# A change to a kernel

A Trainium2 kernel in raw Bass. Each change is traced through the code before it is run; then its result is given, and at the end why.

## The inputs

From the reference program:

~~~python
D_MODEL = 2048
BATCH = 1
SEQ = 256
DEPTH = 2
MEM_TOKENS = 256
EPS = 1e-6
ROPE_THETA = 10000.0
Q_BLOCK = 128
MLA_HEADS = D_MODEL // 256
QK_NOPE_DIM = 128
QK_ROPE_DIM = 64
QK_HEAD_DIM = QK_NOPE_DIM + QK_ROPE_DIM
V_HEAD_DIM = 128
Q_LORA_RANK = D_MODEL // 4
KV_LORA_RANK = D_MODEL // 8
MLA_WIDTH = MLA_HEADS * V_HEAD_DIM
CONV_WIDTH = D_MODEL // 4
CONV_K = 3
MEM_HEADS = 4
MEM_HEAD_DIM = D_MODEL // 16
MEM_WIDTH = MEM_HEADS * MEM_HEAD_DIM
MIX_WIDTH = MLA_WIDTH + CONV_WIDTH + MEM_WIDTH
IN_SPLITS = (Q_LORA_RANK, KV_LORA_RANK, QK_ROPE_DIM, CONV_WIDTH, CONV_WIDTH, CONV_WIDTH, MEM_WIDTH, MIX_WIDTH)
IN_COLS = Q_LORA_RANK + KV_LORA_RANK + QK_ROPE_DIM + 3 * CONV_WIDTH + MEM_WIDTH + MIX_WIDTH
DEPTH_2 = 1
GRID_W = 64
CTX_LEN = 256
N_MIXERS = 3
N_MOD = 6
MLP_HIDDEN = 4 * D_MODEL
NORM_EPS = 1e-6
FNET_GROUPS = 8
FNET_GROUP_DIM = D_MODEL // FNET_GROUPS
HGRN_EXPAND = 128
HGRN_HEADS = D_MODEL // HGRN_EXPAND
HGRN_DK = HGRN_EXPAND
HGRN_CHUNK = 16
def setup_inputs(seed=0):
    out = dict(first_inputs(seed))
    for name, value in second_inputs(seed + 1).items():
        if name != "x":
            out[name + "_2"] = value
    return out
def setup_inputs(seed=0):
    import zlib
    import numpy as np
    out = dict(_drawn_inputs(seed))
    spreads = {}
    factors = {'q_norm_g': 8.0, 'kv_norm_g': 8.0, 'mem_norm_g': 8.0, 'b_mod_2': 6.4, 'norm_g_2': 4.31}
    for name, (base, spread) in spreads.items():
        noise = np.random.default_rng([zlib.crc32(name.encode()), seed]).standard_normal(out[name].shape)
        drawn = base * np.exp(spread * noise) if base else spread * noise
        out[name] = __import__('jax').numpy.asarray(drawn.astype(out[name].dtype))
    for name, factor in factors.items():
        out[name] = (out[name] * factor).astype(out[name].dtype)
    return out
~~~

## The kernel

This version passes the check below. Parts that the changes do not touch are left out, as marked.

~~~python
from contextlib import ExitStack
import concourse.bass as bass
from concourse import mybir
F32 = mybir.dt.float32
F32R = mybir.dt.float32r
I32 = mybir.dt.int32
BF16 = mybir.dt.bfloat16
ALU = mybir.AluOpType
ACT = mybir.ActivationFunctionType
AX_X = mybir.AxisListType.X
P = 128
D = 2048
SEQ = 256
MT = SEQ // P
KT = D // P
DEPTH = 2
HEADS, NOPE, ROPE, VD = 8, 128, 64, 128
QHEAD = NOPE + ROPE
QL, KVL = 512, 256
QLT, KVT = QL // P, KVL // P
CW = 512
CT = CW // P
MH = 4
MIX = HEADS * VD + CW + MH * P
FF = 4 * D
EPS = 1e-6
NMOD = 6
MODCOLS = NMOD * D
C_Q = 0
C_KV = C_Q + QL
C_GB = C_KV + KVL + ROPE
C_GC = C_GB + CW
C_XIN = C_GC + CW
C_QM = C_XIN + CW
C_GATE = C_QM + MH * P
UNITW = 2048
RAW = 4
HIR = 4
CREDIT = 8
AHEAD = 3
LO_POOL = 4
GROUPS = (
# ... lines 43 to 48 left out
NG = len(GROUPS)
UNIT_AT = [sum(g[3] for g in GROUPS[:i]) for i in range(NG + 1)]
LU = UNIT_AT[-1]
LH = 2 * LU
H_AT = [2 * u for u in UNIT_AT]
G_OF = {name: i for i, name in reversed(list(enumerate(g[0] for g in GROUPS)))}
assert LU % RAW == 0 and LH % HIR == 0 and NG % 2 == 1
def acc_of(g):
    return (g + 1) % 2
def group_of(s):
    return max(g for g in range(NG) if H_AT[g] <= s)
ACT_READS = [0, 0] + [g for g in range(1, NG) if GROUPS[g][0] not in ("xin", "gb")]
DVE_READS = [g for g in range(NG) if GROUPS[g][0] in ("uq", "xin", "gb", "gate", "wo")]
ACC_CREDIT = 2
MK_END = H_AT[1] - 2
READS_ACT, READS_DVE = len(ACT_READS), len(DVE_READS)
MU = 96
MCH = MU // 8
MRING = 3
MOD_LEAD = 4
def mod_unit(s):
    return MOD_AT.index(s) if s in MOD_AT else None
GATE_PART = (2, 0, 1, 3)
QK_AT = [59 + 3 * h for h in range(HEADS)] + [84 + 3 * h for h in range(MH)]
NH = HEADS + MH
PT_LAG, PV_LAG = 4, 6
SUM_LAG, ROT_LAG, ROW_LAG, HI_LAG = 2, 4, 7, 8
C_CONV = 2 * KT + QLT + KVT
G_CONST = C_CONV + 3 * CT + 10
MOD_AT = [s for s in range(H_AT[1], LH) if not H_AT[G_OF["uq"]] <= s < H_AT[G_OF["xin"]] + 2][:MU]
X_AT = 0
X_T_AT = 8
LAT_AT = (H_AT[G_OF["gc"] - 1], H_AT[G_OF["gc"]] + 1)
M3_BUSY = [q + PV_LAG for q in QK_AT] + [LAT_AT[1] + ROW_LAG]
MOD_T_AT = [min(t for t in range(MOD_AT[8 * c + 7] + 4, LH + 1) if t - 1 not in M3_BUSY) for c in range(MCH)]
MEM_AT = {f: 4 * (f // 4 - 1) + f % 4 // 2 for f in range(4, KT)}
MEM_HEAD = {f: LH - 10 + 2 * f for f in range(4)}
ENDED = {H_AT[g + 1]: g for g in range(NG)}
PI = 3.1415925
INV_TURN = 0.15915494309189535
ROUNDER = 12582912.0
TURN_PARTS = (6.28125, 0.001934051513671875, 1.255422830581665e-06, 2.430840251310684e-10)
def half_of(s):
    g = GROUPS[group_of(s)]
    return g[2] * g[4] // 2
def build_program(nc, x, memt, positions, small, w_in, w_uq, w_ukv, w_mk, w_mv, w_o, post_g,
                  consts, rope_c, dft, cvec, bmod, ng2, w_mod, w_fnet, w_mlp_in, w_mlp_out, out):
    scratch = nc.dram_tensor("mod_rows", [2 * KT, P], F32).ap()
    ctx = ExitStack()
    with ctx:
        origin = nc.sbuf_base + (-nc.sbuf_base) % 64
        def at(name, shape, kb, dt=F32):
            return nc.alloc_sbuf_tensor_at(name, shape, dt, offset=origin + int(kb * 1024))
        def sem(name):
            return ctx.enter_context(nc.semaphore(name))
# ... lines 104 to 110 left out
        X = at("X", [P, MT, D], 112)
        A = 128
# ... lines 113 to 116 left out
        prob = at("prob", [P, 2, MT, SEQ], A)
        probT = at("probT", [P, MT, SEQ], A + 4)
        U = at("U", [P, CT, SEQ + 2], A + 6)
# ... lines 120 to 122 left out
        O = at("O", [P, KT, SEQ], A + 12)
# ... lines 124 to 126 left out
        V = at("V", [P, MT, HEADS * VD], A + 41)
# ... lines 128 to 134 left out
        rot = at("rot", [P, MT, P], A + 59)
        rawlat = at("rawlat", [P, QLT + KVT, SEQ], A + 32)
        sqlat = at("sqlat", [P, QLT + KVT, SEQ], A + 41)
        memx = at("memx", [P, KT, SEQ], A + 12)
        msq = at("msq", [P, KT, SEQ], 32)
        diag = at("diag", [P, MT, P], A + 12)
        csx = at("csx", [P, MT, 2 * SEQ], A + 14)
        otok = at("otok", [P, MT, D], A + 12)
# ... lines 143 to 146 left out
        AB = at("AB", [P, KT, SEQ], 32)
# ... lines 148 to 159 left out
        ones = at("ones", [P, 8], m + 0.5)
        gs = at("gs", [P, G_CONST], m + 0.5625)
        modT = at("modT", [P, NMOD * KT], m + 0.8125)
        ngs = at("ngs", [P, 4 * KT], m + 1.1875)
        R = at("R", [P, 2 * KT], m + 1.4375)
# ... lines 165 to 169 left out
        sc = at("sc", [P, 64], m + 1.96875)
        SS, MS, RS = 0, 4, 8
        LS, LM, LR = 12, 16, 20
        NM, RSUM, RINV = 24, 28, 32
        PS = 36
        OS, OM, OR = 44, 46, 48
        POW, EPSC, MX = 50, 52, 54
        assert origin + (m + 2.25) * 1024 <= nc.sbuf_top
        acc = [ctx.enter_context(nc.psum_tensor(f"acc{i}", [P, 1024], F32)) for i in range(2)]
        M = [ctx.enter_context(nc.psum_tensor(f"M{i}", [P, 512], F32)) for i in range(4)]
        MODCOL = 480
        raw_in = [sem(f"raw_in{i}") for i in range(RAW)]
        hi_ready, lo_ready = sem("hi_ready"), sem("lo_ready")
        half_used = sem("half_used")
        acc_act, acc_dve = sem("acc_act"), sem("acc_dve")
# ... lines 185 to 190 left out
        tables_ready = sem("tables_ready")
        lo_pool = sem("lo_pool")
        sq_step, pool_step = sem("sq_step"), sem("pool_step")
        mem_sq, mem_sum, mem_ss, mem_rstd, mem_rot, mem_T, mem_row, mem_xn, mem_hi, mem_lo = map(sem, (
            "mem_sq", "mem_sum", "mem_ss", "mem_rstd", "mem_rot", "mem_T", "mem_row", "mem_xn", "mem_hi", "mem_lo"))
        x_ss, x_rstd, x_diag, x_T, x_hi, x_lo = map(sem, ("x_ss", "x_rstd", "x_diag", "x_T", "x_hi", "x_lo"))
        residual_done = sem("residual_done")
        LN = ("raw", "sq", "sum", "ss", "rstd", "rot", "row", "val", "hi", "lo")
# ... lines 199 to 201 left out
        S_ready, mx_ready, nm_ready, exp_ready, inv_ready, P_ready, PT_done, PT_out, PV_done, o_out = map(sem, (
            "S_ready", "mx_ready", "nm_ready", "exp_ready", "inv_ready", "P_ready", "PT_done", "PT_out", "PV_done", "o_out"))
        g_tanh, g_step, y_val, y_hi, y_lo = map(sem, ("g_tanh", "g_step", "y_val", "y_hi", "y_lo"))
        row_sq, o_ss, o_rstd, x_new, zero_set = map(sem, ("row_sq", "o_ss", "o_rstd", "x_new", "zero_set"))
        mod_in = [sem(f"mod_in{i}") for i in range(MRING)]
        mod_used, mod_step, mod_T, mod_out = map(sem, ("mod_used", "mod_step", "mod_T", "mod_out"))
        r_ready, r_T, rows_ready, rows_out = map(sem, ("r_ready", "r_T", "rows_ready", "rows_out"))
        row_in = [sem(f"row_in{i}") for i in range(2)]
        csx_ready, ab_ps, ab_out, ab_val, f_ps, f_pq, f_mix, f_hi, f_lo = map(sem, (
# ... lines 211 to 215 left out
        FN_H, ML_H = DEPTH * LH, DEPTH * LH + 32
# ... lines 217 to 220 left out
        def load_unit(sp, base, u, dst, src):
            sp.wait_ge(half_used, base + 2 * (u - RAW) + 2 + CREDIT)
            sp.dma_start(dst, src).then_inc(raw_in[u % RAW], 16)
        def weight_rows(w, k0, nk, c0, n):
            return w[k0 * P:(k0 + nk) * P, c0:c0 + n].rearrange("(k p) n -> p k n", p=P)
        def slot(u, nk, n):
            return raw[u % RAW][:, 0:nk * n].rearrange("p (k n) -> p k n", k=nk)
        def split_hi(act, base, s, n):
            u = s // 2
            act.wait_ge(raw_in[u % RAW], 2 * base + 16 * (u // RAW + 1))
            act.wait_ge(half_used, base + s - HIR + 1 + CREDIT)
            nc.scalar.activation(whi[s % HIR][:, 0:n], raw[u % RAW][:, (s % 2) * n:(s % 2) * n + n],
                                 ACT.Copy).then_inc(hi_ready, 1)
        def split_lo(engine, unit, base, s, n, done):
            u = s // 2
            engine.wait_ge(hi_ready, base + s + 1)
            part = slice((s % 2) * n, (s % 2) * n + n)
            unit.tensor_tensor(wlo[u % RAW][:, part], raw[u % RAW][:, part],
                               whi[s % HIR][:, 0:n].bitcast(F32), ALU.subtract).then_inc(done, 1)
        def of_pool(s):
            return s % LO_POOL == LO_POOL - 1
        def mm(o, a, b, start, stop):
            return nc.tensor.matmul(o, a, b, start=start, stop=stop, skip_group_check=True)
        def halves(s, width, nk):
            n = nk * width
            hi = whi[s % HIR][:, 0:n].rearrange("p (k n) -> p k n", n=width)
            lo = wlo[s // 2 % RAW][:, (s % 2) * n:(s % 2) * n + n].rearrange("p (k n) -> p k n", n=width)
            return hi, lo
        def fm_half(s, ps, act_in, cols, k0, nk, first, last, width):
            hi, lo = halves(s, width, nk)
            ah, al = act_in
            for kk in range(nk):
                k = k0 + kk
                for t, col in enumerate(cols):
                    o = ps[:, t * SEQ:(t + 1) * SEQ]
                    mm(o, col(hi[:, kk, :]), ah[:, k, :], first and kk == 0 and t % 2 == 0, False)
                    mm(o, col(hi[:, kk, :]), al[:, k, :], False, False)
                    w = mm(o, col(lo[:, kk, :]), ah[:, k, :], False, last and kk == nk - 1)
            return w
        def tm_half(s, ps, act_in, k0, nk, first, last, width):
            hi, lo = halves(s, width, nk)
            ah, al = act_in
            for kk in range(nk):
                k = k0 + kk
                for t in range(MT):
                    o = ps[:, t * width:(t + 1) * width]
                    tok = slice(t * P, (t + 1) * P)
                    mm(o, ah[:, k, tok], hi[:, kk, :], first and kk == 0, False)
                    mm(o, ah[:, k, tok], lo[:, kk, :], False, False)
                    w = mm(o, al[:, k, tok], hi[:, kk, :], False, last and kk == nk - 1)
            return w
        def ukv_half(s, ps, k, first, last):
            hi, lo = halves(s, 512, 1)
            fm_half(s, ps, (kvh, kvl), [lambda w: w[:, 0:NOPE], lambda w: w[:, 256:256 + NOPE]], k, 1, first, last, 512)
            def vcols(w):
                return w[:, 0, :].rearrange("p (h c) -> p h c", h=2)[:, :, NOPE:NOPE + VD]
            for t in range(MT):
                o = ps[:, 512 + t * SEQ:512 + (t + 1) * SEQ].rearrange("p (h c) -> p h c", h=2)
                tok = slice(t * P, (t + 1) * P)
                mm(o, kvh[:, k, tok], vcols(hi), first and t == 0, False)
                mm(o, kvh[:, k, tok], vcols(lo), False, False)
                w = mm(o, kvl[:, k, tok], vcols(hi), False, last)
            return w
        four = [lambda w, t=t: w[:, t * P:(t + 1) * P] for t in range(4)]
        def normed_T(f):
            for t in range(MT):
                w = mm(M[f % 4][:, t * P:(t + 1) * P], X[:, t, f * P:(f + 1) * P], diag[:, t, :], t == 0, t == MT - 1)
            return w
        block = ctx.enter_context(nc.Block())
        @block.sync
        def _(sp):
# ... lines 292 to 294 left out
            with sp.Fori(0, DEPTH) as l:
                def load_mem(b):
                    sp.dma_start(memr[:, b % 2, :, :], memt[4 * b:4 * b + 4].rearrange("k p n -> p k n")).then_inc(memr_in[b % 2], 16)
                def of_layer(w):
                    return w[bass.ds(l, 1)].rearrange("a k n -> (a k) n")
                w_mod_l = w_mod.rearrange("k (l n) -> l k n", l=DEPTH)[bass.ds(l, 1)].rearrange("a k n -> (a k) n")
                def load_mods(u):
                    for s in (2 * u - MOD_LEAD, 2 * u - MOD_LEAD + 1):
                        j = mod_unit(s)
                        if j is not None:
                            sp.wait_ge(mod_used, l * MU + j + 1)
                            sp.dma_start(modw[j % MRING][:, :].rearrange("p (k n) -> p k n", k=2),
                                         weight_rows(w_mod_l, 2 * (j % 8), 2, 512 * (j // 8), 512)).then_inc(mod_in[j % MRING], 16)
# ... lines 308 to 312 left out
                for g, (name, kind, width, units, nk) in enumerate(GROUPS):
                    w, c0 = src[name]
                    for i in range(units):
                        u = UNIT_AT[g] + i
                        if kind == "MEM":
                            load_unit(sp, l * LH, u, slot(u, nk, width), weight_rows(mem_w[i % 2], i // 2 * nk, nk, 0, width))
                            for b in (2, 3):
                                if u == 2 * b - 2:
                                    sp.wait_ge(mem_lo, l * KT + 4 * (b - 1))
                                    load_mem(b)
                            load_mods(u)
# ... lines 324 to 329 left out
                    if g == G_OF["wo"] - 1:
                        sp.wait_ge(o_out, l * NH + NH)
                        sp.wait_ge(conv_step, 12 * l + 12)
                        sp.dma_start(gs[:, :], small[bass.ds(l + 1, 1), :, :].rearrange("a p n -> p (a n)")).then_inc(small_in, 16)
                        sp.dma_start(post[:, :], post_g[bass.ds(l, 1), :].partition_broadcast(P)).then_inc(post_in, 16)
                    if g == G_OF["wo"]:
                        sp.wait_ge(y_lo, l * 4 + 4)
                        load_mem(0)
                        load_mem(1)
            for i in range(4):
                load_unit(sp, FN_H, i, slot(i, 4, 512), weight_rows(w_fnet, 4 * i, 4, 0, 512))
            sp.wait_ge(mod_used, DEPTH * MU + MRING)
            sp.dma_start(cs[:, :, :], dft.rearrange("(t p) n -> p t n", p=P)).then_inc(dft_in, 16)
            sp.wait_ge(rows_ready, 1)
# ... lines 344 to 366 left out
        def _(pool):
            nc.gpsimd.memset(ones[:, :], 1.0).then_inc(ones_set, 1)
            nc.gpsimd.memset(sc[:, POW:POW + 2], -0.5).then_inc(pow_set, 1)
            nc.gpsimd.memset(sc[:, EPSC:EPSC + 2], EPS).then_inc(pow_set, 1)
            pool.wait_ge(pow_set, 2)
            def rstd(s0, m0, r0, step, done):
                nc.gpsimd.tensor_tensor(sc[:, m0:m0 + 2], sc[:, s0:s0 + 2], sc[:, EPSC:EPSC + 2], ALU.add).then_inc(pool_step, 1)
                pool.wait_ge(pool_step, step)
                nc.gpsimd.tensor_tensor(sc[:, r0:r0 + 2], sc[:, m0:m0 + 2], sc[:, POW:POW + 2], ALU.pow).then_inc(done, 1)
            pool.wait_ge(mem_ss, 1)
            rstd(SS, MS, RS, 1, mem_rstd)
            pool.wait_ge(mem_row, 1)
            for f in range(8):
                nc.gpsimd.tensor_tensor(memr[:, f // 4, f % 4, :], memx[:, f, :], mrow[:, :], ALU.mult).then_inc(mem_xn, 1)
            with pool.Fori(0, DEPTH) as l:
                def norm_mem(b, n):
                    pool.wait_ge(memr_in[b % 2], 32 * l + 16 * n)
                    for i in range(4):
                        own = memr[:, b % 2, i, :]
                        nc.gpsimd.tensor_tensor(own, own, mrow[:, :], ALU.mult).then_inc(mem_xn, 1)
# ... lines 387 to 421 left out
        def _(act):
            def squares(src, c, at_step, done, ready=None, ready_at=0):
                for t in range(MT):
                    act.wait_ge(sq_step, at_step + t + 1)
                    if ready is not None:
                        act.wait_ge(ready, ready_at + t + 1)
                    w = nc.scalar.activation(junk[:, :], src[:, t, :], ACT.Square, scale=D ** -0.5, accum_out=sc[:, c + t:c + t + 1])
                    w.then_inc(sq_step, 1)
                act.wait_ge(sq_step, at_step + MT + 1)
                act.sem_inc(done, 1)
            def flat(ap):
                return ap.rearrange("p h n -> p (h n)")
            def row_squares(a, n):
                for t in range(MT):
                    q = junk[:, t * 512 + 1024 * (n % 2):(t + 1) * 512 + 1024 * (n % 2)]
                    w = nc.scalar.activation(q, a[:, t * 512:(t + 1) * 512], ACT.Square, scale=D ** -0.5,
                                             accum_out=sc[:, PS + 4 * t + n:PS + 4 * t + n + 1])
                    w.then_inc(row_sq, 1)
            def round_mem(base, of_layer, f):
                act.wait_ge(mem_xn, of_layer + f + 1)
                if f >= 8:
                    act.wait_ge(half_used, base + 4 * (f // 4 - 2) + 3 + f % 4 // 2 + CREDIT)
                nc.scalar.activation(memh[:, f % 8, :], memr[:, f // 4 % 2, f % 4, :], ACT.Copy,
                                     scale=gs[:, KT + f:KT + f + 1]).then_inc(mem_hi, 1)
# ... lines 446 to 448 left out
            act.dma_start(cv[:, 0:KT], cvec).then_inc(c_in, 16)
            act.dma_start(modT[:, :], bmod).then_inc(vec_in, 16)
            act.dma_start(ngs[:, :], ng2).then_inc(vec_in, 16)
            act.sem_inc(sq_step, 1)
# ... lines 453 to 455 left out
            act.wait_ge(c_in, 16)
            nc.scalar.activation(cv[:, KT:2 * KT], cv[:, 0:KT], ACT.Exp, scale=-1.0).then_inc(c_exp, 1)
            for b in range(4):
                act.wait_ge(mem_in[b], 16)
                four_tiles = slice(4 * b, 4 * b + 4)
                nc.scalar.activation(flat(msq[:, four_tiles, :]), flat(memx[:, four_tiles, :]), ACT.Square).then_inc(mem_sq, 1)
            act.dma_start(X[:, :, :], x.rearrange("(t p) d -> p t d", p=P)).then_inc(x_in, 16)
            act.wait_ge(mem_T, 1)
            nc.scalar.activation(mrow[:, :], M[1][:, 0:SEQ], ACT.Copy).then_inc(mem_row, 1)
            act.wait_ge(small_in, 16)
            act.sem_inc(acc_act, ACC_CREDIT)
            for s in range(AHEAD):
                split_hi(act, 0, s, 1024)
            for f in range(4):
                round_mem(0, 0, f)
            with act.Fori(0, DEPTH) as l:
                base = l * LH
                for s in range(LH + 1):
                    if s < LH:
                        split_hi(act, base, s + AHEAD, half_of((s + AHEAD) % LH))
                    for f in MEM_AT:
                        if s == MEM_AT[f]:
                            round_mem(base, l * KT, f)
                    for f in MEM_HEAD:
# ... lines 480 to 484 left out
                    if X_T_AT <= s < X_T_AT + KT // 2:
                        for f in (2 * (s - X_T_AT), 2 * (s - X_T_AT) + 1):
                            act.wait_ge(x_T, l * KT + f + 1)
                            nc.scalar.activation(Hhi[:, f, :], M[f % 4][:, 0:SEQ], ACT.Copy,
                                                 scale=gs[:, f:f + 1]).then_inc(x_hi, 1)
                    for w, nt in ((0, QLT), (1, KVT)):
                        if s == LAT_AT[w] + HI_LAG:
# ... lines 492 to 544 left out
                    for i in range(4):
                        if s == H_AT[G_OF["gate"] + i + 1] + 2:
                            act.wait_ge(y_val, l * 4 + i + 1)
                            part = GATE_PART[i]
                            nc.scalar.activation(Yhi[:, 4 * part:4 * part + 4, :], gate[:, :, :], ACT.Copy).then_inc(y_hi, 1)
                    for h in range(NH):
                        b = h % 2
                        if s == QK_AT[h]:
                            act.wait_ge(nm_ready, l * NH + h + 1)
                            scale = float(QHEAD if h < HEADS else P) ** -0.5
                            for t in range(MT):
                                w = nc.scalar.activation(prob[:, b, t, :], M[b][:, t * SEQ:(t + 1) * SEQ], ACT.Exp, scale=scale,
                                                         bias=sc[:, NM + 2 * b + t:NM + 2 * b + t + 1],
                                                         accum_out=sc[:, RSUM + 2 * b + t:RSUM + 2 * b + t + 1])
                            w.then_inc(exp_ready, 1)
                        if s == QK_AT[h] + 1:
                            act.wait_ge(inv_ready, l * NH + h + 1)
                            for t in range(MT):
                                w = nc.scalar.activation(prob[:, b, t, :], prob[:, b, t, :], ACT.Copy,
                                                         scale=sc[:, RINV + 2 * b + t:RINV + 2 * b + t + 1])
                            w.then_inc(P_ready, 1)
                        if s == QK_AT[h] + PT_LAG:
                            act.wait_ge(PT_done, l * NH + h + 1)
                            nc.scalar.activation(flat(probT[:, :, :]), M[2][:, :], ACT.Copy).then_inc(PT_out, 1)
                        if s == QK_AT[h] + PV_LAG:
                            act.wait_ge(PV_done, l * NH + h + 1)
                            nc.scalar.activation(O[:, h if h < HEADS else h + CT, :], M[3][:, 0:SEQ], ACT.Copy).then_inc(o_out, 1)
            act.wait_ge(r_T, 1)
            nc.scalar.activation(rows[:, :], M[0][0:2 * KT, 0:P], ACT.Copy).then_inc(rows_ready, 1)
            act.wait_ge(rows_out, 16)
            squares(X, SS + 2, DEPTH * 2, x_ss, x_new, DEPTH * 2)
# ... lines 576 to 601 left out
            def mlp_round(q, ahead):
                base = ML_H + 64 * q
                for s in range(64):
                    if s + AHEAD < ahead:
                        split_hi(act, base, s + AHEAD, 1024)
                    if s in (8, 16, 24, 32):
                        j = s // 8 - 1
                        act.wait_ge(half_used, base + s + CREDIT)
                        nc.scalar.activation(flat(rel[:, :, :]), acc[j % 2][:, :], ACT.Relu).then_inc(m_rel, 1)
                        act.wait_ge(m_sq, 4 * q + j + 1)
                        nc.scalar.activation(Yhi[:, 4 * j:4 * j + 4, :], sqr[:, :, :], ACT.Copy).then_inc(m_hi, 1)
# ... lines 613 to 618 left out
        def _(dve):
            def flat(ap):
                return ap.rearrange("p h n -> p (h n)")
            def tt(o, a, b, op):
                return nc.vector.tensor_tensor(o, a, b, op)
            def step(ins, n):
                ins.then_inc(rope_step, 1)
                dve.wait_ge(rope_step, n)
# ... lines 627 to 634 left out
            step(nc.vector.tensor_scalar(sinT[:, :], sinT[:, :], -PI, PI, ALU.max, ALU.min), n)
            nc.vector.tensor_scalar(cosT[:, :], sinT[:, :], 0.5, None, ALU.mult).then_inc(ang_ready, 1)
            dve.wait_ge(sin_ready, 2)
            nc.vector.tensor_scalar(sinT[:, :], swap[:, :], ropev[:, 1:2], None, ALU.mult)
# ... lines 639 to 641 left out
            step(nc.vector.tensor_scalar(cv[:, KT:2 * KT], cv[:, KT:2 * KT], 1.0, None, ALU.add), n + 3)
            step(nc.vector.reciprocal(cv[:, 2 * KT:], cv[:, KT:2 * KT]), n + 4)
            step(tt(cv[:, 2 * KT:], cv[:, 2 * KT:], cv[:, 0:KT], ALU.mult), n + 5)
            dve.wait_ge(mem_sum, 1)
            nc.vector.tensor_scalar(sc[:, SS:SS + 2], M[0][:, 0:2], 1.0 / D, None, ALU.mult).then_inc(mem_ss, 1)
            dve.wait_ge(mem_rstd, 1)
            dve.wait_ge(ident_in, 16)
            for t in range(MT):
                w = nc.vector.tensor_scalar(rot[:, t, :], ident[:, :], 0.0, sc[:, RS + t:RS + t + 1], ALU.mult, ALU.add)
            w.then_inc(mem_rot, 1)
            dve.sem_inc(mod_used, MRING)
            dve.sem_inc(acc_dve, ACC_CREDIT)
            for s in range(AHEAD):
                split_lo(dve, nc.vector, 0, s, 1024, lo_ready)
            def residual(src, n):
                for t in range(MT):
                    nc.vector.scalar_tensor_tensor(X[:, t, :], src[t], sc[:, OR + t:OR + t + 1], X[:, t, :],
                                                   ALU.mult, ALU.add).then_inc(x_new, 1)
                for t in range(MT):
                    dve.wait_ge(x_new, 2 * n + t + 1)
                    dve.sem_inc(residual_done, 1)
            def x_diagonal():
                for t in range(MT):
                    w = nc.vector.tensor_scalar(diag[:, t, :], ident[:, :], sc[:, RS + 2 + t:RS + 3 + t], None, ALU.mult)
                w.then_inc(x_diag, 1)
            rows_of = [otok[:, t, :] for t in range(MT)]
            def scaled_rows(a, gain, n):
                for t in range(MT):
                    w = tt(otok[:, t, n * 512:(n + 1) * 512], a[:, t * 512:(t + 1) * 512], gain[:, n * 512:(n + 1) * 512], ALU.mult)
                return w
            def row_sums():
                return nc.vector.tensor_reduce(sc[:, OS:OS + 2], sc[:, PS:PS + 8].rearrange("p (t n) -> p t n", t=MT), AX_X, ALU.add)
            def mem_rest(of_layer, f):
                dve.wait_ge(mem_hi, of_layer + f + 1)
                nc.vector.scalar_tensor_tensor(meml[:, f % 8, :], memr[:, f // 4 % 2, f % 4, :], gs[:, KT + f:KT + f + 1],
                                               memh[:, f % 8, :].bitcast(F32), ALU.mult, ALU.subtract).then_inc(mem_lo, 1)
            for f in range(4):
                mem_rest(0, f)
            nc.vector.memset(sc[:, PS:PS + 8], 0.0).then_inc(zero_set, 1)
            dve.wait_ge(mem_xn, 8)
            nc.vector.memset(otok[:, :, :], 0.0).then_inc(zero_set, 1)
            dve.wait_ge(zero_set, 2)
            dve.wait_ge(vec_in, 32)
            dve.wait_ge(x_in, 16)
            with dve.Fori(0, DEPTH) as l:
                base = l * LH
                dve.wait_ge(acc_act, l * READS_ACT + ACC_CREDIT)
                row_sums().then_inc(o_ss, 1)
                for s in range(LH + 1):
                    if s < LH and not of_pool(s + AHEAD):
                        split_lo(dve, nc.vector, base, s + AHEAD, half_of((s + AHEAD) % LH), lo_ready)
                    if s == X_AT:
                        dve.wait_ge(o_rstd, l + 1)
                        dve.wait_ge(acc_dve, l * READS_DVE + ACC_CREDIT)
                        residual(rows_of, l)
                    for f in MEM_AT:
# ... lines 698 to 702 left out
                    if s == X_AT + 5:
                        dve.wait_ge(x_rstd, l + 1)
                        x_diagonal()
                    if s in MOD_T_AT:
                        c = MOD_T_AT.index(s)
                        dve.wait_ge(mod_T, l * MCH + c + 1)
                        cols = modT[:, bass.ds(l * 4 * MCH + 4 * c, 4)]
                        tt(cols, M[3][:, MODCOL:MODCOL + 4], cols, ALU.add).then_inc(mod_out, 1)
                    if X_T_AT <= s < X_T_AT + KT // 2:
                        for f in (2 * (s - X_T_AT), 2 * (s - X_T_AT) + 1):
                            dve.wait_ge(x_hi, l * KT + f + 1)
# ... lines 714 to 716 left out
                    if j is not None:
                        c = j // 8
                        dve.wait_ge(mod_in[j % MRING], MU // MRING * 16 * l + 16 * (j // MRING + 1))
                        if j % 8 == 0 and c >= 2:
                            dve.wait_ge(mod_T, l * MCH + c - 1)
                        for kk in range(2):
                            k = 2 * (j % 8) + kk
# ... lines 724 to 802 left out
                    for i in range(4):
# ... lines 804 to 807 left out
                        if s == e:
                            dve.wait_ge(g_tanh, n)
                            nc.vector.scalar_tensor_tensor(flat(gate[:, :, :]), flat(gate[:, :, :]), 1.0,
                                                           acc[acc_of(G_OF["gate"] + i)][:, :], ALU.add, ALU.mult).then_inc(acc_dve, 1)
                        if s == e + 1:
                            dve.wait_ge(acc_dve, l * READS_DVE + 7 + i + ACC_CREDIT)
                            dve.wait_ge(o_out, l * NH + sum(q + PV_LAG <= e for q in QK_AT))
                            nc.vector.scalar_tensor_tensor(flat(gate[:, :, :]), flat(gate[:, :, :]), 0.5, flat(O[:, own, :]),
                                                           ALU.mult, ALU.mult).then_inc(y_val, 1)
                        if s == e + 2:
                            dve.wait_ge(y_hi, n)
                            tt(Ylo[:, own, :], gate[:, :, :], Yhi[:, own, :].bitcast(F32), ALU.subtract).then_inc(y_lo, 1)
                    if name == "wo":
                        dve.wait_ge(acc_act, l * READS_ACT + sum(r <= g for r in ACT_READS) + ACC_CREDIT)
                        dve.wait_ge(post_in, 16 * l + 16)
                        scaled_rows(a, post, g - G_OF[name]).then_inc(acc_dve, 1)
                    for h in range(NH):
                        b = h % 2
                        n = l * NH + h + 1
                        if s == QK_AT[h]:
                            dve.wait_ge(S_ready, n)
                            nc.vector.tensor_reduce(sc[:, MX + 2 * b:MX + 2 * b + 2], M[b][:, :].rearrange("p (t n) -> p t n", t=MT),
                                                    AX_X, ALU.max).then_inc(mx_ready, 1)
                            dve.wait_ge(mx_ready, n)
                            nc.vector.tensor_scalar(sc[:, NM + 2 * b:NM + 2 * b + 2], sc[:, MX + 2 * b:MX + 2 * b + 2],
                                                    -float(QHEAD if h < HEADS else P) ** -0.5, None, ALU.mult).then_inc(nm_ready, 1)
                            dve.wait_ge(exp_ready, n)
                            nc.vector.reciprocal(sc[:, RINV + 2 * b:RINV + 2 * b + 2], sc[:, RSUM + 2 * b:RSUM + 2 * b + 2]).then_inc(inv_ready, 1)
            dve.wait_ge(acc_act, ACT0)
            row_sums().then_inc(o_ss, 1)
            dve.wait_ge(mod_out, DEPTH * MCH)
            def mod(i):
                return modT[:, i * KT:(i + 1) * KT]
            def ng(i):
                return ngs[:, i * KT:(i + 1) * KT]
            tt(R[:, 0:KT], mod(2), ng(1), ALU.mult)
            tt(R[:, KT:], mod(5), ng(3), ALU.mult).then_inc(r_ready, 1)
            nc.vector.scalar_tensor_tensor(A1[:, :], mod(1), 1.0, ng(0), ALU.add, ALU.mult)
            nc.vector.tensor_scalar(S1[:, :], mod(0), float(SEQ), None, ALU.mult)
# ... lines 847 to 917 left out
            dve.wait_ge(acc_dve, DVE1 + 16)
            tt(fin[0][:, :], otok[:, 0, :], rowb[1][:, :], ALU.mult).then_inc(fin_dve, 1)
            dve.wait_ge(fin_dve, 1)
            dve.wait_ge(fin_pool, 1)
# ... lines 922 to 924 left out
        def _(pe):
            pe.sem_inc(half_used, CREDIT)
            pe.wait_ge(ident_in, 16)
            pe.wait_ge(ones_set, 1)
            for k in range(KT):
                if k % 4 == 0:
                    pe.wait_ge(mem_sq, k // 4 + 1)
                for t in range(MT):
                    i = mm(M[0][:, t:t + 1], msq[:, k, t * P:(t + 1) * P], ones[:, 0:1], k == 0 and t == 0, k == KT - 1)
            i.then_inc(mem_sum, 1)
            pe.wait_ge(mem_rot, 1)
            for t in range(MT):
                i = nc.tensor.transpose(M[1][:, t * P:(t + 1) * P], rot[:, t, :], ident[:, :])
            i.then_inc(mem_T, 1)
            with pe.Fori(0, DEPTH) as l:
                base = l * LH
                def mod_sums_read(s):
                    c = sum(t <= s for t in MOD_T_AT)
                    if c:
                        pe.wait_ge(mod_out, l * MCH + c)
                def wait_lo(s):
                    if of_pool(s):
                        pe.wait_ge(lo_pool, l * (LH // LO_POOL) + s // LO_POOL + 1)
                    else:
                        pe.wait_ge(lo_ready, l * (LH - LH // LO_POOL) + s + 1 - (s + 1) // LO_POOL)
# ... lines 950 to 1137 left out
def kernel(**inputs):
# ... lines 1139 to 1142 left out
    def fm(v):
        return np.ascontiguousarray(np.moveaxis(v.reshape(*v.shape[:-1], -1, P), -1, -2))
# ... lines 1145 to 1150 left out
    sign = np.tile(np.repeat(np.array([-1.0, 1.0], np.float32), half), 2)
    rope_c = np.stack([np.tile(freq, P // half), sign], axis=1).astype(np.float32)
# ... lines 1153 to 1168 left out
    aps = {k: nc.dram_tensor(f"in_{k}", v.shape, mybir.dt.from_np(v.dtype), kind="ExternalInput").ap() for k, v in arrays.items()}
    out = nc.dram_tensor("out_0", [SEQ, D], F32, kind="ExternalOutput").ap()
# ... lines 1171 to 1174 left out
~~~

## The check

Each version is built for the chip and then run in the instruction-level simulator with its race detector on. The run must end, and the outputs must be finite and agree with the reference within bounds. A version can fail by a data race, a semaphore race, a deadlock, NaN or inf, wrong values, a read of memory that it has not written, or a refusal by the build. The simulator fills memory that was never written with NaN and refuses most reads of bytes that still belong to an earlier tile.

## Change 1, to the kernel above

~~~diff
--- before.py
+++ after.py
@@ -80,7 +80,7 @@
 X_T_AT = 8
 LAT_AT = (H_AT[G_OF["gc"] - 1], H_AT[G_OF["gc"]] + 1)
 M3_BUSY = [q + PV_LAG for q in QK_AT] + [LAT_AT[1] + ROW_LAG]
-MOD_T_AT = [min(t for t in range(MOD_AT[8 * c + 7] + 4, LH + 1) if t - 1 not in M3_BUSY) for c in range(MCH)]
+MOD_T_AT = [min(t for t in range(MOD_AT[8 * c + 7] + 6, LH) if t - 1 not in M3_BUSY) for c in range(MCH)]
 MEM_AT = {f: 4 * (f // 4 - 1) + f % 4 // 2 for f in range(4, KT)}
 MEM_HEAD = {f: LH - 10 + 2 * f for f in range(4)}
 ENDED = {H_AT[g + 1]: g for g in range(NG)}
@@ -135,7 +135,7 @@
         rot = at("rot", [P, MT, P], A + 59)
         rawlat = at("rawlat", [P, QLT + KVT, SEQ], A + 32)
         sqlat = at("sqlat", [P, QLT + KVT, SEQ], A + 41)
-        memx = at("memx", [P, KT, SEQ], A + 12)
+        memx = at("memx", [P, KT, SEQ], 48)
         msq = at("msq", [P, KT, SEQ], 32)
         diag = at("diag", [P, MT, P], A + 12)
         csx = at("csx", [P, MT, 2 * SEQ], A + 14)
@@ -174,7 +174,8 @@
         PS = 36
         OS, OM, OR = 44, 46, 48
         POW, EPSC, MX = 50, 52, 54
-        assert origin + (m + 2.25) * 1024 <= nc.sbuf_top
+        modS = at("modS", [P, 4 * MCH], m + 2.25)
+        assert origin + (m + 2.4375) * 1024 <= nc.sbuf_top
         acc = [ctx.enter_context(nc.psum_tensor(f"acc{i}", [P, 1024], F32)) for i in range(2)]
         M = [ctx.enter_context(nc.psum_tensor(f"M{i}", [P, 512], F32)) for i in range(4)]
         MODCOL = 480
@@ -191,8 +192,8 @@
         tables_ready = sem("tables_ready")
         lo_pool = sem("lo_pool")
         sq_step, pool_step = sem("sq_step"), sem("pool_step")
-        mem_sq, mem_sum, mem_ss, mem_rstd, mem_rot, mem_T, mem_row, mem_xn, mem_hi, mem_lo = map(sem, (
-            "mem_sq", "mem_sum", "mem_ss", "mem_rstd", "mem_rot", "mem_T", "mem_row", "mem_xn", "mem_hi", "mem_lo"))
+        mem_sq, mem_add, mem_sum, mem_ss, mem_rstd, mem_rot, mem_T, mem_row, mem_xn, mem_hi, mem_lo = map(sem, (
+            "mem_sq", "mem_add", "mem_sum", "mem_ss", "mem_rstd", "mem_rot", "mem_T", "mem_row", "mem_xn", "mem_hi", "mem_lo"))
         x_ss, x_rstd, x_diag, x_T, x_hi, x_lo = map(sem, ("x_ss", "x_rstd", "x_diag", "x_T", "x_hi", "x_lo"))
         residual_done = sem("residual_done")
         LN = ("raw", "sq", "sum", "ss", "rstd", "rot", "row", "val", "hi", "lo")
@@ -204,7 +205,7 @@
         g_tanh, g_step, y_val, y_hi, y_lo = map(sem, ("g_tanh", "g_step", "y_val", "y_hi", "y_lo"))
         row_sq, o_ss, o_rstd, x_new, zero_set = map(sem, ("row_sq", "o_ss", "o_rstd", "x_new", "zero_set"))
         mod_in = [sem(f"mod_in{i}") for i in range(MRING)]
-        mod_used, mod_step, mod_T, mod_out = map(sem, ("mod_used", "mod_step", "mod_T", "mod_out"))
+        mod_used, mod_step, mod_T, mod_out, mod_done = map(sem, ("mod_used", "mod_step", "mod_T", "mod_out", "mod_done"))
         r_ready, r_T, rows_ready, rows_out = map(sem, ("r_ready", "r_T", "rows_ready", "rows_out"))
         row_in = [sem(f"row_in{i}") for i in range(2)]
         csx_ready, ab_ps, ab_out, ab_val, f_ps, f_pq, f_mix, f_hi, f_lo = map(sem, (
@@ -332,7 +333,7 @@
                         sp.wait_ge(conv_step, 12 * l + 12)
                         sp.dma_start(gs[:, :], small[bass.ds(l + 1, 1), :, :].rearrange("a p n -> p (a n)")).then_inc(small_in, 16)
                         sp.dma_start(post[:, :], post_g[bass.ds(l, 1), :].partition_broadcast(P)).then_inc(post_in, 16)
-                    if g == G_OF["wo"]:
+                    if g == G_OF["wo"] + 1:
                         sp.wait_ge(y_lo, l * 4 + 4)
                         load_mem(0)
                         load_mem(1)
@@ -368,6 +369,7 @@
             nc.gpsimd.memset(ones[:, :], 1.0).then_inc(ones_set, 1)
             nc.gpsimd.memset(sc[:, POW:POW + 2], -0.5).then_inc(pow_set, 1)
             nc.gpsimd.memset(sc[:, EPSC:EPSC + 2], EPS).then_inc(pow_set, 1)
+            nc.gpsimd.memset(otok[:, :, :], 0.0).then_inc(zero_set, 1)
             pool.wait_ge(pow_set, 2)
             def rstd(s0, m0, r0, step, done):
                 nc.gpsimd.tensor_tensor(sc[:, m0:m0 + 2], sc[:, s0:s0 + 2], sc[:, EPSC:EPSC + 2], ALU.add).then_inc(pool_step, 1)
@@ -460,12 +462,12 @@
                 four_tiles = slice(4 * b, 4 * b + 4)
                 nc.scalar.activation(flat(msq[:, four_tiles, :]), flat(memx[:, four_tiles, :]), ACT.Square).then_inc(mem_sq, 1)
             act.dma_start(X[:, :, :], x.rearrange("(t p) d -> p t d", p=P)).then_inc(x_in, 16)
+            act.sem_inc(acc_act, ACC_CREDIT)
+            for s in range(AHEAD):
+                split_hi(act, 0, s, 1024)
             act.wait_ge(mem_T, 1)
             nc.scalar.activation(mrow[:, :], M[1][:, 0:SEQ], ACT.Copy).then_inc(mem_row, 1)
             act.wait_ge(small_in, 16)
-            act.sem_inc(acc_act, ACC_CREDIT)
-            for s in range(AHEAD):
-                split_hi(act, 0, s, 1024)
             for f in range(4):
                 round_mem(0, 0, f)
             with act.Fori(0, DEPTH) as l:
@@ -473,6 +475,28 @@
                 for s in range(LH + 1):
                     if s < LH:
                         split_hi(act, base, s + AHEAD, half_of((s + AHEAD) % LH))
+                    for h in range(NH):
+                        b = h % 2
+                        if s == QK_AT[h]:
+                            act.wait_ge(nm_ready, l * NH + h + 1)
+                            scale = float(QHEAD if h < HEADS else P) ** -0.5
+                            for t in range(MT):
+                                w = nc.scalar.activation(prob[:, b, t, :], M[b][:, t * SEQ:(t + 1) * SEQ], ACT.Exp, scale=scale,
+                                                         bias=sc[:, NM + 2 * b + t:NM + 2 * b + t + 1],
+                                                         accum_out=sc[:, RSUM + 2 * b + t:RSUM + 2 * b + t + 1])
+                            w.then_inc(exp_ready, 1)
+                        if s == QK_AT[h] + PT_LAG:
+                            act.wait_ge(PT_done, l * NH + h + 1)
+                            nc.scalar.activation(flat(probT[:, :, :]), M[2][:, :], ACT.Copy).then_inc(PT_out, 1)
+                        if s == QK_AT[h] + PV_LAG:
+                            act.wait_ge(PV_done, l * NH + h + 1)
+                            nc.scalar.activation(O[:, h if h < HEADS else h + CT, :], M[3][:, 0:SEQ], ACT.Copy).then_inc(o_out, 1)
+                    if s in MOD_T_AT:
+                        c = MOD_T_AT.index(s)
+                        if c == 0:
+                            act.wait_ge(mod_done, l)
+                        act.wait_ge(mod_T, l * MCH + c + 1)
+                        nc.scalar.activation(modS[:, 4 * c:4 * c + 4], M[3][:, MODCOL:MODCOL + 4], ACT.Copy).then_inc(mod_out, 1)
                     for f in MEM_AT:
                         if s == MEM_AT[f]:
                             round_mem(base, l * KT, f)
@@ -549,26 +573,12 @@
                             nc.scalar.activation(Yhi[:, 4 * part:4 * part + 4, :], gate[:, :, :], ACT.Copy).then_inc(y_hi, 1)
                     for h in range(NH):
                         b = h % 2
-                        if s == QK_AT[h]:
-                            act.wait_ge(nm_ready, l * NH + h + 1)
-                            scale = float(QHEAD if h < HEADS else P) ** -0.5
-                            for t in range(MT):
-                                w = nc.scalar.activation(prob[:, b, t, :], M[b][:, t * SEQ:(t + 1) * SEQ], ACT.Exp, scale=scale,
-                                                         bias=sc[:, NM + 2 * b + t:NM + 2 * b + t + 1],
-                                                         accum_out=sc[:, RSUM + 2 * b + t:RSUM + 2 * b + t + 1])
-                            w.then_inc(exp_ready, 1)
                         if s == QK_AT[h] + 1:
                             act.wait_ge(inv_ready, l * NH + h + 1)
                             for t in range(MT):
                                 w = nc.scalar.activation(prob[:, b, t, :], prob[:, b, t, :], ACT.Copy,
                                                          scale=sc[:, RINV + 2 * b + t:RINV + 2 * b + t + 1])
                             w.then_inc(P_ready, 1)
-                        if s == QK_AT[h] + PT_LAG:
-                            act.wait_ge(PT_done, l * NH + h + 1)
-                            nc.scalar.activation(flat(probT[:, :, :]), M[2][:, :], ACT.Copy).then_inc(PT_out, 1)
-                        if s == QK_AT[h] + PV_LAG:
-                            act.wait_ge(PV_done, l * NH + h + 1)
-                            nc.scalar.activation(O[:, h if h < HEADS else h + CT, :], M[3][:, 0:SEQ], ACT.Copy).then_inc(o_out, 1)
             act.wait_ge(r_T, 1)
             nc.scalar.activation(rows[:, :], M[0][0:2 * KT, 0:P], ACT.Copy).then_inc(rows_ready, 1)
             act.wait_ge(rows_out, 16)
@@ -642,8 +652,18 @@
             step(nc.vector.tensor_scalar(cv[:, KT:2 * KT], cv[:, KT:2 * KT], 1.0, None, ALU.add), n + 3)
             step(nc.vector.reciprocal(cv[:, 2 * KT:], cv[:, KT:2 * KT]), n + 4)
             step(tt(cv[:, 2 * KT:], cv[:, 2 * KT:], cv[:, 0:KT], ALU.mult), n + 5)
+            for i in range(3):
+                dve.wait_ge(mem_sq, i + 2)
+                if i:
+                    dve.wait_ge(mem_add, i)
+                tt(flat(msq[:, 0:4, :]), flat(msq[:, 0:4, :]), flat(msq[:, 4 * i + 4:4 * i + 8, :]), ALU.add).then_inc(mem_add, 1)
+            for i, n in ((3, 2), (4, 1)):
+                dve.wait_ge(mem_add, i)
+                tt(flat(msq[:, 0:n, :]), flat(msq[:, 0:n, :]), flat(msq[:, n:2 * n, :]), ALU.add).then_inc(mem_add, 1)
+            split_lo(dve, nc.vector, 0, 0, 1024, lo_ready)
             dve.wait_ge(mem_sum, 1)
             nc.vector.tensor_scalar(sc[:, SS:SS + 2], M[0][:, 0:2], 1.0 / D, None, ALU.mult).then_inc(mem_ss, 1)
+            split_lo(dve, nc.vector, 0, 1, 1024, lo_ready)
             dve.wait_ge(mem_rstd, 1)
             dve.wait_ge(ident_in, 16)
             for t in range(MT):
@@ -651,8 +671,7 @@
             w.then_inc(mem_rot, 1)
             dve.sem_inc(mod_used, MRING)
             dve.sem_inc(acc_dve, ACC_CREDIT)
-            for s in range(AHEAD):
-                split_lo(dve, nc.vector, 0, s, 1024, lo_ready)
+            split_lo(dve, nc.vector, 0, 2, 1024, lo_ready)
             def residual(src, n):
                 for t in range(MT):
                     nc.vector.scalar_tensor_tensor(X[:, t, :], src[t], sc[:, OR + t:OR + t + 1], X[:, t, :],
@@ -678,8 +697,6 @@
             for f in range(4):
                 mem_rest(0, f)
             nc.vector.memset(sc[:, PS:PS + 8], 0.0).then_inc(zero_set, 1)
-            dve.wait_ge(mem_xn, 8)
-            nc.vector.memset(otok[:, :, :], 0.0).then_inc(zero_set, 1)
             dve.wait_ge(zero_set, 2)
             dve.wait_ge(vec_in, 32)
             dve.wait_ge(x_in, 16)
@@ -690,6 +707,19 @@
                 for s in range(LH + 1):
                     if s < LH and not of_pool(s + AHEAD):
                         split_lo(dve, nc.vector, base, s + AHEAD, half_of((s + AHEAD) % LH), lo_ready)
+                    for h in range(NH):
+                        b = h % 2
+                        n = l * NH + h + 1
+                        if s == QK_AT[h]:
+                            dve.wait_ge(S_ready, n)
+                            nc.vector.tensor_reduce(sc[:, MX + 2 * b:MX + 2 * b + 2], M[b][:, :].rearrange("p (t n) -> p t n", t=MT),
+                                                    AX_X, ALU.max).then_inc(mx_ready, 1)
+                            dve.wait_ge(mx_ready, n)
+                            nc.vector.tensor_scalar(sc[:, NM + 2 * b:NM + 2 * b + 2], sc[:, MX + 2 * b:MX + 2 * b + 2],
+                                                    -float(QHEAD if h < HEADS else P) ** -0.5, None, ALU.mult).then_inc(nm_ready, 1)
+                        if s == QK_AT[h] + 1:
+                            dve.wait_ge(exp_ready, n)
+                            nc.vector.reciprocal(sc[:, RINV + 2 * b:RINV + 2 * b + 2], sc[:, RSUM + 2 * b:RSUM + 2 * b + 2]).then_inc(inv_ready, 1)
                     if s == X_AT:
                         dve.wait_ge(o_rstd, l + 1)
                         dve.wait_ge(acc_dve, l * READS_DVE + ACC_CREDIT)
@@ -703,11 +733,10 @@
                     if s == X_AT + 5:
                         dve.wait_ge(x_rstd, l + 1)
                         x_diagonal()
-                    if s in MOD_T_AT:
-                        c = MOD_T_AT.index(s)
-                        dve.wait_ge(mod_T, l * MCH + c + 1)
-                        cols = modT[:, bass.ds(l * 4 * MCH + 4 * c, 4)]
-                        tt(cols, M[3][:, MODCOL:MODCOL + 4], cols, ALU.add).then_inc(mod_out, 1)
+                    if s == MOD_T_AT[-1] + 1:
+                        dve.wait_ge(mod_out, l * MCH + MCH)
+                        cols = modT[:, bass.ds(l * 4 * MCH, 4 * MCH)]
+                        tt(cols, modS[:, :], cols, ALU.add).then_inc(mod_done, 1)
                     if X_T_AT <= s < X_T_AT + KT // 2:
                         for f in (2 * (s - X_T_AT), 2 * (s - X_T_AT) + 1):
                             dve.wait_ge(x_hi, l * KT + f + 1)
@@ -821,21 +850,9 @@
                         dve.wait_ge(acc_act, l * READS_ACT + sum(r <= g for r in ACT_READS) + ACC_CREDIT)
                         dve.wait_ge(post_in, 16 * l + 16)
                         scaled_rows(a, post, g - G_OF[name]).then_inc(acc_dve, 1)
-                    for h in range(NH):
-                        b = h % 2
-                        n = l * NH + h + 1
-                        if s == QK_AT[h]:
-                            dve.wait_ge(S_ready, n)
-                            nc.vector.tensor_reduce(sc[:, MX + 2 * b:MX + 2 * b + 2], M[b][:, :].rearrange("p (t n) -> p t n", t=MT),
-                                                    AX_X, ALU.max).then_inc(mx_ready, 1)
-                            dve.wait_ge(mx_ready, n)
-                            nc.vector.tensor_scalar(sc[:, NM + 2 * b:NM + 2 * b + 2], sc[:, MX + 2 * b:MX + 2 * b + 2],
-                                                    -float(QHEAD if h < HEADS else P) ** -0.5, None, ALU.mult).then_inc(nm_ready, 1)
-                            dve.wait_ge(exp_ready, n)
-                            nc.vector.reciprocal(sc[:, RINV + 2 * b:RINV + 2 * b + 2], sc[:, RSUM + 2 * b:RSUM + 2 * b + 2]).then_inc(inv_ready, 1)
             dve.wait_ge(acc_act, ACT0)
             row_sums().then_inc(o_ss, 1)
-            dve.wait_ge(mod_out, DEPTH * MCH)
+            dve.wait_ge(mod_done, DEPTH)
             def mod(i):
                 return modT[:, i * KT:(i + 1) * KT]
             def ng(i):
@@ -926,11 +943,9 @@
             pe.sem_inc(half_used, CREDIT)
             pe.wait_ge(ident_in, 16)
             pe.wait_ge(ones_set, 1)
-            for k in range(KT):
-                if k % 4 == 0:
-                    pe.wait_ge(mem_sq, k // 4 + 1)
-                for t in range(MT):
-                    i = mm(M[0][:, t:t + 1], msq[:, k, t * P:(t + 1) * P], ones[:, 0:1], k == 0 and t == 0, k == KT - 1)
+            pe.wait_ge(mem_add, 5)
+            for t in range(MT):
+                i = mm(M[0][:, t:t + 1], msq[:, 0, t * P:(t + 1) * P], ones[:, 0:1], True, True)
             i.then_inc(mem_sum, 1)
             pe.wait_ge(mem_rot, 1)
             for t in range(MT):
~~~

### Trace

1. Hunks in order.
- `MOD_T_AT` uses `+ 6` and stops before `LH`.
- `memx` moves from A+12 to 48.
- `modS` is a new [P, 48] F32 tile, 192 bytes at m+2.25.
- Semaphores `mem_add` and `mod_done` are new.
- `load_mem(0)` and `load_mem(1)` are issued one group later.
- The `otok` memset moves from DVE to Pool.
- The ACT credit and its first three `split_hi` move before `mem_T`.
- ACT exp, probT copy and O copy move to the front of a step, followed by a new copy M[3] to `modS` that increments `mod_out`.
- DVE gets a tree of additions over `msq`, and its three prologue `split_lo` are spread out.
- The DVE max and negation move to the front of the step, and the reciprocal moves to the next step.
- DVE adds `modS` to `modT` once per layer.
- PE sums `msq` with two matmuls.

2. Tree over `msq`. The additions wait for `mem_sq` 2, 3 and 4, and the second and third also wait for `mem_add` 1 and 2. They fold tiles 4-7, 8-11 and 12-15 into 0-3. The next pair waits for `mem_add` 3 and 4 and folds 2 tiles, then 1. That makes five increments, and PE waits for `mem_add` 5. Each read-after-write on DVE has a semaphore. The sum of 16 tiles ends in `msq[:, 0, :]`.

3. PE sum. Both matmuls into M[0] have start True. The second clears the has_written bits of the bank but not the data, as the Trainium skill's PSUM page states. Neither column accumulates further, so M[0][:, 0] survives. `mem_sum` is on the last matmul, and matmuls complete in program order. Closed.

4. `memx` at 48. It takes 16 KiB, 48 to 64, and `msq` ends at 48, so those two do not overlap. The owners of 48 to 64 are in left-out lines. Among printed accesses, Pool reads `memx` for f = 0..7 and increments `mem_xn`. DVE lost its `mem_xn` 8 wait, but the `mem_rest` for f = 6, 7 at s = 1 follows `mem_hi`, which follows `mem_xn` 7 and 8. Feature stores begin at s = 8, after that. No printed line collides.

5. `otok` memset on Pool. It covers A+12 to A+28, which `memx` has vacated. `zero_set` reaches 2 only from the Pool memset and the DVE memset of `PS`, and DVE waits for 2. `diag` at the same address is written at s = 5, later. Closed.

6. Earlier `split_hi`. For s = 0..2 it needs `half_used` of 5, 6, 7. PE adds 8 at its start, so no wait blocks there. In DVE, `split_lo` 0 precedes the `mem_sum` wait and needs only `hi_ready` 1, which ACT gives before its `mem_T` wait. No cycle.

7. Name `n`. The new loop `for i, n in ((3, 2), (4, 1))` rebinds `n` after the rope steps used it. Printed later uses set `n` anew or sit near left-out lines. No printed use is broken.

8. Softmax. At QK_AT, DVE gives `nm_ready` and ACT takes exp. At +1 DVE waits for `exp_ready`, takes the reciprocal and increments `inv_ready`, and ACT waits for it near the end of its step. Before it waits, ACT has issued `split_hi` of that step, which DVE's `split_lo` needs. The pair has no cycle.

9. `modS` storage and arithmetic. ACT reads PSUM fp32 and writes SBUF, which is legal. Twelve copies of 4 columns fill 48. DVE waits for `mod_out` l*12 + 12 before it reads all 48. In the next layer ACT waits for `mod_done` l before chunk 0. The last step of the list is at most LH − 1, so the DVE test `MOD_T_AT[-1] + 1` falls within the LH + 1 steps. Final readers wait for `mod_done` 2. Whether the range up to `LH` is nonempty depends on `GROUPS`, which is left out.

10. Bank M[3] is shared by PV (columns 0:256) and the mod sums (480:484). Which steps coincide? H_AT values are even, so `MOD_AT[8c+7]` is odd and t before adjustment is odd, stepping by 8 after the excluded span. QK_AT + 6 gives 65, 68, 71, 74, 77, 80, 83, 86, 90, 93, 96, 99. The odd ones are 65, 71, 77, 83, 93, 99. Modulo 8 these cover 1, 7, 5, 3, so some odd t should meet one of them whatever the group sizes, if the run of chunks spans those steps. The filter tests only t − 1, which is even here, and 64, 70, 76, 82, 92, 98 are not busy. Thus t equal to a PV step is allowed.

11. ACT at such a step s = t = QK_AT[h] + 6. First comes `act.wait_ge(PV_done, l * NH + h + 1)`, and only afterwards the copy with `.then_inc(mod_out, 1)`. What does PE need before PV? `mod_sums_read(s)` counts `t <= s`, so at the same s it waits for this very chunk's `mod_out`. The calls themselves are left out. The filter on t − 1 suggests that the sum is written one step before t and PV at QK + PV_LAG. PE must let the reader of M[3] finish before PV writes that bank, or the bank collides.

12. Before the change DVE gave `mod_out` after only `mod_T`, independently of `PV_done`. Now PE waits for `mod_out` before PV, and ACT waits for `PV_done` before it can issue the copy. ACT is in order, so neither moves. The other engines follow into waits on `half_used` and `hi_ready`. If PV is guarded with the previous step's count instead, the cycle vanishes; the printed text does not show the call.

13. `load_mem` one group later. It still waits for `y_lo` l*4 + 4. The `round_mem` head loads begin at LH − 10 + 2f, and group wo + 1 is issued by SP ahead of that through the ring. No cycle is visible.

14. Weighing. Prologue sum, memset and `modS` close. The strongest fault is the order of the two ACT blocks at a shared step on M[3]: the `PV_done` wait stands before the `mod_out` increment on which PE's guard of the same bank depends. The forecast is a hang in the first layer, around the first heads' PV. The left-out PE calls are the remaining doubt.

Verdict before the run: it deadlocks (chance of passing: 36 in 100).

### Result

The version deadlocked.

~~~text
DeadlockException: Deadlock detected!
simulate(): machine quiescent with 33 timeline(s) still parked — deadlock:
  core 0 I-12960: parked on SemWait { wait: SyncWait { sync_type: semaphore, id: 106, ant_name: Some("half_used"), wait_mode: sem_ge_reg, wait_value: None, wait_reg: Some("SP_tmp_771") }, receive_overhead_ns: 0 }
  core 0 I-1964: parked on SemWait { wait: SyncWait { sync_type: semaphore, id: 104, ant_name: Some("hi_ready"), wait_mode: sem_ge_reg, wait_value: None, wait_reg: Some("Pool_tmp_1961") }, receive_overhead_ns: 35 }
  core 0 I-2782: parked on SemWait { wait: SyncWait { sync_type: semaphore, id: 188, ant_name: Some("PV_done"), wait_mode: sem_ge_reg, wait_value: None, wait_reg: Some("Activation_tmp_2574") }, receive_overhead_ns: 8 }
  core 0 I-5204: parked on SemWait { wait: SyncWait { sync_type: semaphore, id: 180, ant_name: Some("S_ready"), wait_mode: sem_ge_reg, wait_value: None, wait_reg: Some("DVE_tmp_5102") }, receive_overhead_ns: 7 }
  core 0 I-8921: parked on SemWait { wait: SyncWait { sync_type: semaphore, id: 206, ant_name: Some("mod_out"), wait_mode: sem_ge_reg, wait_value: None, wait_reg: Some("PE_tmp_8918") }, receive_overhead_ns: 29 }
[cut]
~~~

## Trying a fix

Steps 11 and 12 found it. In the message, Activation (I-2782) waits for `PV_done` and PE (I-8921) for `mod_out`; the printed list is cut. The `modS` copy must precede every `PV_done` wait of its step. Moving it keeps the new schedule; no other printed copy releases M[3] this late.

~~~diff
--- before.py
+++ after.py
@@ -476,4 +476,10 @@
                     if s < LH:
                         split_hi(act, base, s + AHEAD, half_of((s + AHEAD) % LH))
+                    if s in MOD_T_AT:
+                        c = MOD_T_AT.index(s)
+                        if c == 0:
+                            act.wait_ge(mod_done, l)
+                        act.wait_ge(mod_T, l * MCH + c + 1)
+                        nc.scalar.activation(modS[:, 4 * c:4 * c + 4], M[3][:, MODCOL:MODCOL + 4], ACT.Copy).then_inc(mod_out, 1)
                     for h in range(NH):
                         b = h % 2
@@ -492,10 +498,4 @@
                             act.wait_ge(PV_done, l * NH + h + 1)
                             nc.scalar.activation(O[:, h if h < HEADS else h + CT, :], M[3][:, 0:SEQ], ACT.Copy).then_inc(o_out, 1)
-                    if s in MOD_T_AT:
-                        c = MOD_T_AT.index(s)
-                        if c == 0:
-                            act.wait_ge(mod_done, l)
-                        act.wait_ge(mod_T, l * MCH + c + 1)
-                        nc.scalar.activation(modS[:, 4 * c:4 * c + 4], M[3][:, MODCOL:MODCOL + 4], ACT.Copy).then_inc(mod_out, 1)
                     for f in MEM_AT:
                         if s == MEM_AT[f]:
~~~

ACT now gives `mod_out` after `mod_T` alone, so PE can pass its M[3] guard and issue the PV that ACT awaits next. The new risk is that `mod_T` is awaited before the exp of a shared step; the filter on t - 1 suggests PE makes those sums one step earlier, which needs nothing later from ACT. Counts and storage stay the same. The moved `memx` and left-out PE guards could still hide a second fault. Chance of passing: 83 in 100.

The patched version passed the check.

The run confirms that the cycle is gone with the `modS` copy first; it was not run on a chip. The patch cures the fault, dropping no wait. It gives up a little: where blocks share a step, the exp, probT and O copies now queue behind the `mod_T` wait. That PE makes the sums one step earlier remains a guess at left-out lines. The try's "after `mod_T` alone" leaves out the wait for `mod_done` in front of chunk 0; DVE's addition of the layer before meets it. No other hunk was tested alone.

## Why change 1 failed

The rule that decides the case comes from the code and a skill page: an in-order stream cannot reach an increment that stands behind a wait whose producer needs that increment. In the passing kernel DVE gave `mod_out` in its own stream, with no `PV_done` wait in that step in front of it. The Trainium skill's page on hangs lists unsatisfiable semaphore waits as a cause, so a chip would hang too.

The trace in hindsight. The forecast of a deadlock was right. Steps 11 and 12 decided it; step 10 supplied the shared steps, and its sums (65, 71, 77, 83, 93, 99) recount correctly. Its "are not busy" was not shown: the last entry of `M3_BUSY`, `LAT_AT[1] + ROW_LAG`, is also even and depends on the left-out `GROUPS`. Step 12's "The other engines follow into waits on `half_used` and `hi_ready`" leaves out DVE, which is parked on `S_ready`. The place of PE's `mod_sums_read` calls was a guess at left-out lines; PE's parked wait, and a patched version that only moves ACT's copy, speak against step 12's doubt about a previous step's count. Step 14's "in the first layer, around the first heads' PV" is not shown by the message. Step 4's owners of 48 to 64 and step 13's head loads rested partly on left-out lines; the patched version keeps both changes and passes.

To carry over. When an instruction that gives an increment moves to another engine or to another place in its stream, list the waits that now stand before it in that stream. Check that none of them needs, directly or through other engines, something that comes only after a wait for that increment. Where blocks fire only at some steps, check the steps at which they coincide.
